# A change to a kernel

A Trainium2 kernel in Tile. Each change is traced through the code before it is run; then its result is given, and at the end why.

## The inputs

From the reference program:

~~~python
D_MODEL = 1024
BATCH = 1
SEQ = 1024
DEPTH = 2
DEC_BATCH = 1
DEC_SEQ = 64
PAST_LEN = 512
CHUNK = 64
CONV_WIDTH = 4
EPS = 1e-6
D_LRU = 512
LRU_BLOCKS = 8
LRU_BLOCK_DIM = D_LRU // LRU_BLOCKS
LRU_C = 8.0
N_ATT_HEADS = 8
N_KV_HEADS = 2
ATT_HEAD_DIM = 64
D_ATT = N_ATT_HEADS * ATT_HEAD_DIM
D_KV = N_KV_HEADS * ATT_HEAD_DIM
N_IDX_HEADS = 4
IDX_DIM = 64
TOPK_MAX = 256
Q_BLOCK = 64
NUM_BUCKETS = 32
MAX_DISTANCE = 128
SSD_HEADS = 16
SSD_HEAD_DIM = 64
D_SSD = SSD_HEADS * SSD_HEAD_DIM
SSD_GROUPS = 2
D_STATE = 128
SSD_CONV_DIM = D_SSD + 2 * SSD_GROUPS * D_STATE
SSD_CHUNK = 64
D_MIX = D_LRU + D_ATT + D_SSD
SPLITS = (D_LRU, D_LRU, D_ATT, D_KV, D_KV, D_ATT, N_IDX_HEADS * IDX_DIM, IDX_DIM, N_IDX_HEADS, D_SSD, SSD_CONV_DIM, SSD_HEADS)
D_IN_PROJ = 2 * D_LRU + 2 * D_ATT + 2 * D_KV + N_IDX_HEADS * IDX_DIM + IDX_DIM + N_IDX_HEADS + D_SSD + SSD_CONV_DIM + SSD_HEADS
kernel_name = 'hymba_lru_dsa_ssd_streaming_step'
~~~

The reference program's inputs, by name, type and shape:

~~~text
x_prompt: float32 [1, 1024, 1024]
x_sample: float32 [1, 64, 1024]
cache_att_k: float32 [2, 1, 512, 2, 64]
cache_att_v: float32 [2, 1, 512, 2, 64]
cache_idx_k: float32 [2, 1, 512, 64]
state_lru_conv: float32 [2, 1, 3, 512]
state_lru_h: float32 [2, 1, 512]
state_ssd_conv: float32 [2, 1, 3, 1536]
state_ssd_h: float32 [2, 1, 16, 64, 128]
norm_w: float32 [2, 1024]
w_in: float32 [2, 1024, 5204]
lru_conv_w: float32 [2, 4, 512]
lru_conv_b: float32 [2, 512]
lru_w_a: float32 [2, 8, 64, 64]
lru_b_a: float32 [2, 512]
lru_w_x: float32 [2, 8, 64, 64]
lru_b_x: float32 [2, 512]
lru_lambda: float32 [2, 512]
att_q_norm: float32 [2, 64]
att_k_norm: float32 [2, 64]
rel_bias: float32 [32, 8]
ssd_conv_w: float32 [2, 4, 1536]
ssd_conv_b: float32 [2, 1536]
ssd_dt_bias: float32 [2, 16]
ssd_a_log: float32 [2, 16]
ssd_d: float32 [2, 16]
ssd_norm: float32 [2, 1024]
w_out: float32 [2, 2048, 1024]
~~~

## The kernel

This version passes the check below. Parts that the changes do not touch are left out, as marked.

~~~python
import numpy as np
from contextlib import ExitStack, contextmanager
import concourse.bass as bass
import concourse.tile as tile
import concourse.bacc as _bacc
from concourse import mybir
from concourse.bass_utils import run_bass_kernel_spmd as _run
from concourse._compat import with_exitstack
F32 = mybir.dt.float32
F32R = mybir.dt.float32r
BF = mybir.dt.bfloat16
I32 = mybir.dt.int32
AF = mybir.ActivationFunctionType
OP = mybir.AluOpType
AX = mybir.AxisListType.X
PSUM = bass.MemoryType.PSUM
DRAM = bass.MemoryType.DRAM
DEPTH = 2
PLAN = ('k0 v0', 'x8 z2 x10 x0 q0 x1 x2 z3 x3 q1 x9 x11 x4 q2 x5 x6 q3 x7',
        's0 z4 s0 s0 a0 s0 z5 s0 s0 a1 s0 z6 s0 s0 a2 s0 z7 s0 s0 a3',
        's1 l0 s1 s1 g0 s1 l1 s1 s1 g1 s1 l2 s1 s1 g2 s1 l3 s1 s1 g3', '')
RATE = 1.95
RAW = 2
U1 = 1
HG = ((0, 2, 4, 5, 6), (3, 5, 7))
KV = 1
YV = (0, 2, 3, 6)
YL = (1, 5, 7)
LATE = 100
AHEAD = 100
LEAD = 200
RB = 2
G2 = 5
IZ = (1, 0, 1, 1, 1, 0, 0)
LENG = (lambda v, g: v, lambda v, g: v)
DM = 1024
TP = 1024
TS = 64
T = TP + TS
PAST = 512
NT = 9
PW = T + 3
RW = T + 6
EIN = 5204
EPS = 1e-6
KTOP = 256
KTOP_S = (PAST + TS) // 4
BIG = float(2.0 ** 100)
FILL = -3.0e38
CH = ((0, 384), (384, 768), (768, T))
O_XL, O_GL, O_Q, O_K, O_V, O_GA, O_QI, O_KI, O_Z, O_XBC, O_DT = (
    0, 512, 1024, 1536, 1664, 1792, 2304, 2560, 2628, 3652, 5188)
BUCKET_FROM = (0, 1, 2, 3, 4, 5, 6, 7, 8, 12, 16, 23, 32, 46, 64, 91)
BLOCKS = [O_KI] + [o + 128 * i for o, n in ((O_QI, 2), (O_XL, 4), (O_GL, 4), (O_Q, 4), (O_K, 1), (O_V, 1), (O_GA, 4),
                                            (O_Z, 8), (O_XBC, 12)) for i in range(n)]
P_DT, P_A, P_D, P_QK, P_ALL = 160, 176, 192, 200, 328
def bucket_table():
    t = np.zeros((32, 384), np.float32)
    for m in range(384):
        rel = m - 255
        n = abs(rel)
        b = max(i for i in range(16) if BUCKET_FROM[i] <= n) + (16 if rel > 0 else 0)
        t[b, m] -= 1.0
        t[15, m] += 1.0
    return t
def rows_of(t):
    return 128 if t < 8 else TS
def pieces(a, b):
    out = []
    if a < TP:
        out.append((a, min(b, TP), a))
    if b > TP:
        s = max(a, TP)
        out.append((s, b, s + 3))
    return out
@with_exitstack
def body(ctx, tc, I, O):
    nc = tc.nc
    V, G, S, PE, SP = nc.vector, nc.gpsimd, nc.scalar, nc.tensor, nc.sync
    def dram(x, off, ap):
        return bass.AP(tensor=x.tensor, offset=x.offset + off, ap=ap)
    def pool(stack, name, **kw):
        kw.setdefault("bufs", 1)
        if kw.get("space") != DRAM:
            kw.setdefault("reuse_waits", "tile")
        return stack.enter_context(tc.tile_pool(name=name, **kw))
    @contextmanager
    def later(n):
        at = tc.cur_priority
        tc.cur_priority = at + n
        yield
        tc.cur_priority = at
# ... lines 93 to 98 left out
    def bank(tag, bufs):
        return psum.tile([128, 512], F32, name=tag, bufs=bufs)
    def mm_bank():
        return bank("mm", 3)
    def tp_bank():
        return bank("tp", 2)
    def s1_bank():
        return bank("s1", 1)
    def s2_bank():
        return bank("s2", 2)
    it = const.tile([128, 128], I32, name="it")
    G.iota(it, pattern=[[1, 128]], base=0, channel_multiplier=-1)
    identr = const.tile([128, 128], F32R, name="identr")
    V.tensor_scalar(identr, it, 0.0, None, op0=OP.is_equal)
    ident = identr.bitcast(F32)
    triu = const.tile([128, 128], F32, name="triu")
    V.tensor_scalar(triu, it, 0.0, None, op0=OP.is_ge)
    ones = const.tile([128, 128], F32, name="ones")
# ... lines 117 to 119 left out
    kb = const.tile([128, 7], F32, name="kb")
    ka = const.tile([128, 7], F32, name="ka")
    kn = const.tile([128, 7], F32, name="kn")
# ... lines 123 to 126 left out
    biasd = drp.tile([8, 128, 384], F32, name="biasd")
    def spread_bias(p):
        tab = p.tile([32, 384], F32, name="tab")
        SP.dma_start(tab, I["bucket_table"])
        rb = p.tile([32, 8], F32, name="rb")
        SP.dma_start(rb, I["rel_bias"])
        bp = s2_bank()
        PE.matmul(bp[:8, :384], rb, tab, start=True, stop=True)
        bv = lay.tile([128, 384], F32, name="g2", bufs=G2)[:8]
        S.activation(bv, bp[:8, :384], AF.Copy)
        SP.dma_start(biasd, bv[:, None, :].to_broadcast([8, 128, 384]))
    def rsqrt(ss, n, scale, tag, rows=128):
        x = small.tile([128, n], F32, name="rs_x" + tag)
        y = small.tile([128, n], F32, name="rs_y" + tag)
        t = small.tile([128, n], F32, name="rs_t" + tag)
        sh = small.tile([128, n], I32, name="rs_s" + tag)
        x, y, t, sh = x[:rows], y[:rows], t[:rows], sh[:rows]
        V.tensor_scalar(x, ss, scale, EPS, op0=OP.mult, op1=OP.add)
        V.tensor_scalar(sh, x.bitcast(I32), 1, None, op0=OP.logical_shift_right)
        V.tensor_scalar(y.bitcast(I32), sh, -1, 0x5f3759df, op0=OP.mult, op1=OP.add)
# ... lines 147 to 151 left out
    def softplus(out, x, n, tag, sign=1.0, where=None):
        e = (where or small).tile([128, n], F32, name="sp_e" + tag, bufs=1)
        z = (where or small).tile([128, n], F32, name="sp_z" + tag, bufs=1)
        z2 = (where or small).tile([128, n], F32, name="sp_z2" + tag, bufs=1)
        q = (where or small).tile([128, n], F32, name="sp_q" + tag, bufs=1)
        S.activation(e, x, AF.Abs)
        S.activation(e, e, AF.Exp, scale=-1.0)
        V.tensor_scalar(z, e, 2.0, None, op0=OP.add)
        V.reciprocal(z, z)
        V.tensor_tensor(z, z, e, op=OP.mult)
        V.tensor_tensor(z2, z, z, op=OP.mult)
        V.tensor_scalar(q, z2, 1.0 / 17, None, op0=OP.mult)
        for i in range(7, 0, -1):
            V.scalar_tensor_tensor(q, q, 1.0 / (2 * i + 1), z2, op0=OP.add, op1=OP.mult)
        V.scalar_tensor_tensor(q, q, 1.0, z, op0=OP.add, op1=OP.mult)
        V.tensor_scalar(z, x, sign, 0.0, op0=OP.mult, op1=OP.max)
        V.scalar_tensor_tensor(out, q, 2.0, z, op0=OP.mult, op1=OP.add)
    def load(block):
        raw = wts.tile([128, 1024], F32, name="wraw", bufs=RB)
        SP.dma_start(raw, block)
        return raw
    def split(raw, eng):
        hi = wts.tile([128, 1024], F32R, name="whi")
        lo = wts.tile([128, 1024], F32R, name="wlo")
        S.activation(hi, raw, AF.Copy)
        eng.tensor_tensor(lo, raw, hi.bitcast(F32), op=OP.subtract)
        return hi.rearrange("p (k c) -> p k c", k=8), lo.rearrange("p (k c) -> p k c", k=8)
    def weights(block, eng=G):
        with tc.high_priority(offset=AHEAD):
            return split(load(block), eng)
    streams = pool(ctx, "streams", side="right")
    def stream(k):
        out = []
        for q in "hl":
            t0 = streams.tile([128, 768], F32R, name=f"st{q}{k}a")
            t1 = streams.tile([128, T - 768], F32R, name=f"st{q}{k}b")
            out.append((t0[:, 0:384], t0[:, 384:768], t1))
        return out
    def three(ps, ws, xs, ci, c0=0):
        hi, lo = ws
        for k, (xh, xl) in enumerate(xs):
            PE.matmul(ps, hi[:, k, :], xh[ci][:, c0:], start=k == 0, stop=False)
            PE.matmul(ps, hi[:, k, :], xl[ci][:, c0:], start=False, stop=False)
            PE.matmul(ps, lo[:, k, :], xh[ci][:, c0:], start=False, stop=k == len(xs) - 1)
    def steps(gen, n=None):
        for _ in gen:
            if n is not None:
                n -= 1
                if n == 0:
                    return
    xd = [drp.tile([128, T], F32, name=f"xd{d}") for d in range(8)]
    X = {}
    stX = ExitStack()
    xpool = pool(stX, "X")
    pk = [lay.tile([128, P_ALL], F32, name=f"pk{l}") for l in range(DEPTH)]
    def load_x(ci):
        a, b = CH[ci]
        for d in range(8):
            X[d, ci] = xpool.tile([128, b - a], F32, name=f"X{d}_{ci}")
            SP.dma_start(X[d, ci], I["x_t"][128 * d:128 * d + 128, a:b])
    def first_sums(ci):
        a, b = CH[ci]
        acc = xpool.tile([128, 384], F32, name="xacc", bufs=2)[:, :b - a]
        for d in range(8):
            sq = xpool.tile([128, 384], F32, name="xsq", bufs=4)[:, :b - a]
            S.activation(sq if d else acc, X[d, ci], AF.Square)
            if d:
                V.tensor_tensor(acc, acc, sq, op=OP.add)
        return token_sums(acc, ci)
    def spread(r, t0, dst):
        dg = lay.tile([128, 384], F32, name="dg")
        for t in range(t0, t0 + 3):
            n = rows_of(t)
            c = (t - t0) * 128
            V.tensor_scalar(dg[:n, c:c + n], ident[:n, :n], r[:n, t - t0:t - t0 + 1], None, op0=OP.mult)
        n = 384 if t0 < 6 else 256
        PE.matmul(dst[:, :n], ones, dg[:, :n], start=True, stop=True)
        if t0 == 6:
            PE.matmul(dst[:, 256:320], ones[:TS], dg[:TS, 256:320], start=True, stop=True)
    def token_sums(sqs, ci):
        ps = s2_bank()
# ... lines 233 to 235 left out
        ss = small.tile([128, 3], F32, name="ssg")
# ... lines 237 to 243 left out
    for l in range(DEPTH):
        L = lambda n: n + str(l)
# ... lines 246 to 250 left out
        parh = lay.tile([128, 72], F32, name="parh")
        sp4 = lay.tile([128, 8], F32, name="sp4")
        stc = lay.tile([128, 104], F32, name="stc")
        shared = lay.tile([128, 2400], F32, name="shared")
        kw_c, qi_0 = shared[:, :T], shared[:, T:2 * T]
        mask, at = [], 0
        for w in nks:
            mask.append(shared.bitcast(BF)[:, at:at + w])
            at += w
        cumd = drp.tile([16, T], F32, name=L("cumd"))
        yad = [drp.tile([128, T], F32, name=L(f"yad{i}_")) for i in range(4)]
        ybd = [drp.tile([128, T], F32, name=L(f"ybd{i}_")) for i in range(4)]
        ycd = [drp.tile([128, T], F32, name=L(f"ycd{i}_")) for i in range(8)]
        gad = drp.tile([128, 4, T], F32, name=L("gad"))
        gzd = [drp.tile([128, 4, T], F32, name=L(f"gzd{i}_")) for i in range(2)]
        xsd = [drp.tile([128, 4, PW], F32, name=L(f"xsd{i}_")) for i in range(3)]
        qnd = drp.tile([128, NT, 512], F32, name=L("qnd"))
        kvd = drp.tile([128, NT, 256], F32, name=L("kvd"))
        H = [stream(d) for d in range(8)]
        def w_in(c):
            return I["w_in"][l, BLOCKS.index(c)]
        with ExitStack() as st:
            pp = pool(st, L("par"), side="right")
            lead = []
            raws = []
            for ci, c in enumerate((O_KI, O_QI)):
                if l:
                    lead.append(weights(w_in(c), LENG[l](V, G)))
                    continue
                load_x(ci)
                if ci == 0:
                    SP.dma_start(pk[0], I["par"][0])
                raws.append(load(w_in(c)))
            if l == 0:
                load_x(2)
                SP.dma_start(pk[1], I["par"][1])
            for ci, (a, b) in enumerate(CH):
                ss = token_sums(sqs[ci], ci) if l else first_sums(ci)
                rp = s1_bank()
                spread(rsqrt(ss, 3, 1.0 / DM, "h"), 3 * ci, rp)
                if raws:
                    lead = [split(raw, V) for raw in raws]
                    raws = []
                for d in range(8):
                    hf = pp.tile([128, 384], F32, name="hf", bufs=4)
                    if (d, ci) in X:
                        x_ = X[d, ci]
                    else:
                        x_ = pp.tile([128, 384], F32, name="xin", bufs=6)
                        SP.dma_start(x_, xd[d][:, a:b])
                    V.scalar_tensor_tensor(hf[:, :b - a], x_, nw[:, d:d + 1], rp[:, :b - a],
                                           op0=OP.mult, op1=OP.mult)
                    S.activation(H[d][0][ci], hf[:, :b - a], AF.Copy)
                    (G if d % 8 in HG[l] else V).tensor_tensor(H[d][1][ci], hf[:, :b - a], H[d][0][ci].bitcast(F32),
                                                      op=OP.subtract)
                with later(LEAD):
                    for ws, dst, skip in zip(lead, (kw_c, qi_0), (0, 256)):
                        c0 = max(skip - a, 0)
                        ps = mm_bank()
                        three(ps[:, c0:b - a], ws, H, ci, c0)
                        S.activation(dst[:, a + c0:b], ps[:, c0:b - a], AF.Copy)
        X = {}
        stX.close()
        stP = ExitStack()
        one = pool(stP, L("one"))
        dt, ctk, te, dec = [one.tile([128, NT, 16], F32, name=n) for n in ("dt", "ctk", "te", "dec")]
        V.tensor_scalar(parh[:, 60:68], par[:, 132:140], 0.5, None, op0=OP.mult)
        softplus(sp4[:, 4:8], par[:, 140:144], 4, "l", sign=-1.0)
        V.tensor_scalar(sp4[:, 0:4], sp4[:, 4:8], -4.0, None, op0=OP.mult)
        V.tensor_scalar(sp4[:, 4:8], sp4[:, 4:8], 4.0, None, op0=OP.mult)
        S.activation(aneg, aneg, AF.Exp)
        V.tensor_scalar(aneg, aneg, -1.0, None, op0=OP.mult)
        V.tensor_scalar(qkw[:, 0, :], qkw[:, 0, :], -0.125, None, op0=OP.mult)
        stS = ExitStack()
        scp = pool(stS, L("sc"), side="right")
        sc = [scp.tile([128, nks[j]], F32, name=f"sc{j}") for j in range(7)]
        topk = [None]
        def projection(c, evac, skip=0):
            ws = weights(w_in(c), V if topk[0] is None else G)
            for ci, (a, b) in enumerate(CH):
                c0 = max(skip - a, 0)
                ps = mm_bank()
                three(ps[:, :b - a - c0], ws, H, ci, c0)
                evac(a + c0, b, ps)
                yield
        def project(c, evac, skip=0):
            steps(projection(c, evac, skip))
            pace()
        owed = [0.0]
        def pace():
            if topk[0] is not None:
                owed[0] += RATE
                n = int(owed[0])
                owed[0] -= n
                with later(LATE):
                    steps(topk[0], n)
        def to_row(dst):
            return lambda a, b, ps: S.activation(dst[:, a:b], ps[:, :b - a], AF.Copy)
        def to_tokens(src, dst):
            for t0, t1 in ((0, 4), (4, 8), (8, 9)):
                ps = tp_bank()
                for t in range(t0, t1):
                    n = rows_of(t)
                    PE.transpose(ps[:n, (t - t0) * 128:(t - t0 + 1) * 128], src[:, t * 128:t * 128 + n], ident)
                n = rows_of(t0)
                S.activation(dst[:n, t0:t1, :], ps[:n, :(t1 - t0) * 128].rearrange("p (t c) -> p t c", c=128), AF.Copy)
        def gate(c, out):
            def evac(a, b, ps):
                g2 = lay.tile([128, 384], F32, name="g2", bufs=G2)[:, :b - a]
                S.activation(g2, ps[:, :b - a], AF.Tanh, scale=0.5)
                V.scalar_tensor_tensor(g2, g2, 1.0, ps[:, :b - a], op0=OP.add, op1=OP.mult)
                SP.dma_start(out[:, a:b], g2)
            return projection(c, evac)
        def z_block(t):
            if t >= 4:
                return gate(O_Z + 128 * t, gzd[1][:, t - 4])
            def evac(a, b, ps):
                g2 = lay.tile([128, 384], F32, name="g2", bufs=G2)[:, :b - a]
                S.activation(g2, ps[:, :b - a], AF.Silu)
                SP.dma_start(gzd[0][:, t, a:b], g2)
            return projection(O_Z + 128 * t, evac)
        def early():
            for t in range(2):
                yield from z_block(t)
        g = nq = hl = None
        def run(plan):
            nonlocal hl
            for w in plan.split():
                kind, i = w[0], int(w[1:])
                if kind in "xX":
# ... lines 381 to 399 left out
        with ExitStack() as st:
# ... lines 401 to 403 left out
            kwt = p.tile([128, NT, 128], F32, name="kwt")
            V.memset(kwt[TS:, 8, :], 0.0)
            kist = p.tile([128, 2, TP + PAST + TS], F32R, name="kist")
# ... lines 407 to 409 left out
            pki = p.tile([128, PAST], F32, name="pki")
            SP.dma_start(pki, I["cache_idx_k"][l])
            S.activation(kist[:, 0, TP:TP + PAST], pki, AF.Copy)
            V.tensor_tensor(kist[:, 1, TP:TP + PAST], pki, kist[:, 0, TP:TP + PAST].bitcast(F32), op=OP.subtract)
            for src, n, c0, w in ((kwt[:, 0:4, 0:64], 128, 0, 4), (kwt[:, 4:8, 0:64], 128, 512, 4),
                                  (kwt[:TS, 8:9, 0:64], TS, TP + PAST, 1)):
                khl = p2.tile([128, 4, 4, 64], F32R, name="khl")
                sb = src[:, :, None, :].to_broadcast([n, w, 2, 64])
                S.activation(khl[:n, :w, 0:2, :], sb, AF.Copy)
                V.tensor_tensor(khl[:n, :w, 2:4, :], sb, khl[:n, :w, 0:2, :].bitcast(F32), op=OP.subtract)
                for part in range(2):
                    ps = tp_bank()
                    for t in range(w):
                        PE.transpose(ps[:, t * n:t * n + n].bitcast(F32R),
                                     khl[:n, t, 2 * part:2 * part + 2, :].rearrange("p a c -> p (a c)"),
                                     identr[:n, :n])
                    S.activation(kist[:, part, c0:c0 + w * n], ps[:, :w * n], AF.Copy)
            zs = early()
            def fill(n):
                if n:
                    with later(LEAD):
                        steps(zs, n)
            qi_1 = cm.tile([128, T], F32, name="cmA")
            project(O_QI + 128, to_row(qi_1), 256)
            qic = [qi_0, qi_1]
            for j, zn in zip((6, 5, 4, 3, 2, 1, 0), IZ):
                fill(zn)
                t = j + 2
                n = rows_of(t)
                ps = tp_bank()
                for i in range(2):
                    PE.transpose(ps[:n, i * 128:(i + 1) * 128], qic[i][:, t * 128:t * 128 + n], ident)
                qhl = p2.tile([128, 4, 2, 64], F32R, name="qhl")
                pv = ps[:n, :256].rearrange("p (h c) -> p h c", h=4)
                S.activation(qhl[:n, :, 0, :], pv, AF.Copy)
                V.tensor_tensor(qhl[:n, :, 1, :], pv, qhl[:n, :, 0, :].bitcast(F32), op=OP.subtract)
                ps = tp_bank()
                for h in range(4):
                    PE.transpose(ps[:, h * n:(h + 1) * n].bitcast(F32R),
                                 qhl[:n, h].rearrange("p a c -> p (a c)"), identr[:n, :n])
                qist = p2.tile([128, 4, 128], F32R, name="qist")
                S.activation(qist[:, :, :n], ps[:, :4 * n].rearrange("p (h q) -> p h q", h=4), AF.Copy)
                base = 0 if j < 6 else TP
                for c0 in range(0, nks[j], 512):
                    c1 = min(c0 + 512, nks[j])
                    for h in range(4):
                        ps = (s2_bank, mm_bank, s2_bank, s1_bank)[h]()
                        for part in range(2):
                            PE.matmul(ps[:n, :c1 - c0], qist[:, h, :n], kist[:, part, base + c0:base + c1],
                                      start=part == 0, stop=part == 1)
                        wq = kwt[:n, t, 64 + h:65 + h]
                        if h == 0:
                            V.tensor_scalar(sc[j][:n, c0:c1], ps[:n, :c1 - c0], 0.0, wq, op0=OP.max, op1=OP.mult)
                            continue
                        r = p2.tile([128, 512], F32, name="relu", bufs=3)
                        S.activation(r[:n, :c1 - c0], ps[:n, :c1 - c0], AF.Relu)
                        V.scalar_tensor_tensor(sc[j][:n, c0:c1], r[:n, :c1 - c0], wq, sc[j][:n, c0:c1],
                                               op0=OP.mult, op1=OP.add)
                if j < 6:
                    G.memset(sc[j][0:64, nks[j] - 64:nks[j]], FILL)
            V.tensor_tensor(dt, kwt[:, :, 112:128], dtb[:, None, :].to_broadcast([128, NT, 16]), op=OP.add)
            dtf = dt.rearrange("p t h -> p (t h)")
            softplus(dtf, dtf, NT * 16, "d", where=p)
            V.memset(dt[TS:, 8, :], 0.0)
            dta = p.tile([128, NT, 16], F32, name="dta")
            V.tensor_tensor(dta, dt, aneg[:, None, :].to_broadcast([128, NT, 16]), op=OP.mult)
            daf = dta.rearrange("p t h -> p (t h)")
            ps = tp_bank()
            PE.matmul(ps[:, 0:144], triu, daf, start=True, stop=True)
            PE.matmul(ps[:, 144:288], ones, daf, start=True, stop=True)
            V.tensor_copy(ctk.rearrange("p t h -> p (t h)"), ps[:, 0:144])
            tef = te.rearrange("p t h -> p (t h)")
            V.tensor_tensor(tef, ps[:, 144:288], ctk.rearrange("p t h -> p (t h)"), op=OP.subtract)
            S.activation(tef, tef, AF.Exp)
            S.activation(dec.rearrange("p t h -> p (t h)"), ps[:, 144:288], AF.Exp)
            cumt = cm.tile([128, T], F32, name="cmA")[:16]
            for t0, t1 in ((0, 4), (4, 8), (8, 9)):
                ps = tp_bank()
                w = 0
                for t in range(t0, t1):
                    n = rows_of(t)
                    PE.matmul(ps[:16, w:w + n], dta[:n, t, :], triu[:n, :n], start=True, stop=True)
                    w += n
                S.activation(cumt[:, t0 * 128:t0 * 128 + w], ps[:16, :w], AF.Copy)
            SP.dma_start(cumd, cumt)
            if l == 0:
                spread_bias(p)
        steps(zs)
        def select():
            by_act = range(3, 7)
            f = {n: scp.tile([128, 7], F32, name=n) for n in ("cnt", "kq", "lim", "sg", "thr")}
            f.update({n: scp.tile([128, 7], I32, name=n) for n in ("M", "cand", "keep", "half")})
            V.memset(f["cnt"], 0.0)
            V.memset(f["M"], 0)
            def part(j):
                return 128 if j < 6 else TS
            def col(name, j):
                return f[name][:part(j), j:j + 1]
            def count(j, thr, out, op):
                n = part(j)
                junk = scp.tile([128, 1024], BF, name="junk", bufs=2)[:n, :nks[j]]
                V.tensor_scalar(junk, sc[j][:n], thr, None, op0=op, op1=OP.add, accum_out=out)
                return junk
            def signs(j, cand, out):
                n = part(j)
                junk = scp.tile([128, 1024], BF, name="junka", bufs=2)[:n, :nks[j]]
                S.activation(junk, sc[j][:n], AF.Sign, scale=-1.0, bias=cand, accum_out=out)
            def flip(j):
                V.tensor_scalar(sc[j][:part(j)], sc[j][:part(j)], col("sg", j), None, op0=OP.mult)
            for j in range(7):
                count(j, 0.0, col("cnt", j), OP.is_ge)
            V.tensor_tensor(f["kq"], ka, kb, op=OP.add)
            V.tensor_tensor(f["sg"], f["cnt"], f["kq"], op=OP.is_ge)
            V.tensor_tensor(f["kq"], f["sg"], kb, op=OP.mult)
            V.tensor_tensor(f["kq"], f["kq"], ka, op=OP.add)
            V.tensor_scalar(f["sg"], f["sg"], 2.0, -1.0, op0=OP.mult, op1=OP.add)
            V.tensor_tensor(f["lim"], kn, f["kq"], op=OP.subtract)
            V.tensor_tensor(f["lim"][:, 3:], f["lim"][:, 3:], f["kq"][:, 3:], op=OP.subtract)
            for j in range(7):
                flip(j)
            yield
            for bit in range(30, -1, -1):
                V.tensor_scalar(f["cand"], f["M"], 1 << bit, None, op0=OP.bitwise_or)
                for j in range(7):
                    c = col("cand", j).bitcast(F32)
                    if j in by_act:
                        signs(j, c, col("cnt", j))
                    else:
                        count(j, c, col("cnt", j), OP.is_lt)
                V.tensor_tensor(f["keep"], f["cnt"], f["lim"], op=OP.is_le)
                V.copy_predicated(f["M"], f["keep"], f["cand"])
                yield
            M, half, cand, keep = [f[n][:, 3:] for n in ("M", "half", "cand", "keep")]
            V.tensor_scalar(half, M, 0xffff, None, op0=OP.bitwise_and)
            V.tensor_scalar(half, half, 1, None, op0=OP.add)
            V.tensor_scalar(cand, M, 16, None, op0=OP.logical_shift_right)
            V.tensor_scalar(keep, half, 16, None, op0=OP.logical_shift_right)
# ... lines 547 to 555 left out
            for j in range(7):
# ... lines 557 to 560 left out
                eq = scp.tile([128, 1024], BF, name="junk", bufs=2)[:n, :nks[j]]
                V.tensor_scalar(eq, sc[j][:n], thr, None, op0=OP.is_equal)
                need = small.tile([128, 1], F32, name="need")
                V.tensor_scalar(need[:n], col("cnt", j), 1.0, float(kk[j] - nks[j]), op0=OP.mult, op1=OP.add)
                V.tensor_tensor_scan(sc[j][:n], ones[:n, 0:1].to_broadcast([n, nks[j]]), eq, 0.0,
                                     op0=OP.mult, op1=OP.add)
                V.scalar_tensor_tensor(eq, sc[j][:n], need[:n], eq, op0=OP.is_le, op1=OP.mult)
                V.tensor_tensor(le, le, eq, op=OP.subtract)
                V.tensor_scalar(mask[j][:n], le, BIG, None, op0=OP.mult)
                yield
        def normed(pl, n1, n2, off, wi, dst, c0):
            cmb = pl.tile([128, NT * 128], F32, name=n1)[:, :T]
            project(off, to_row(cmb))
            qt = pl.tile([128, NT * 128], F32, name=n2).rearrange("p (t h c) -> p t h c", t=NT, h=2)
            V.memset(qt[TS:, 8], 0.0)
            qss = small.tile([128, NT, 2], F32, name="qss")
            V.memset(qss[TS:, 8], 1.0)
            for t0 in (0, 3, 6):
# ... lines 579 to 581 left out
                                 cmb[:, t * 128:t * 128 + rows_of(t)], ident)
                qsq = lay.tile([128, 384], F32, name="g2", bufs=G2).rearrange("p (t h c) -> p t h c", t=3, h=2)
                for f, e, n in ((0, 3, 128),) if t0 < 6 else ((0, 2, 128), (2, 3, TS)):
                    pv = ps[:n, f * 128:e * 128].rearrange("p (t h c) -> p t h c", h=2, c=64)
                    S.activation(qsq[:n, f:e], pv, AF.Square)
                    V.tensor_tensor(qt[:n, t0 + f:t0 + e], pv,
                                    qkw[:n, wi:wi + 1, None, :].to_broadcast([n, e - f, 2, 64]), op=OP.mult)
                    V.tensor_reduce(qss[:n, t0 + f:t0 + e], qsq[:n, f:e], axis=AX, op=OP.add)
            qr = rsqrt(qss.rearrange("p t h -> p (t h)"), 2 * NT, 1.0 / 64, "q")
            qb = qr.rearrange("p (t h) -> p t h", h=2)[:, :, :, None].to_broadcast([128, NT, 2, 64])
            (V if wi else G).tensor_tensor(qt, qt, qb, op=OP.mult)
            SP.dma_start(dst[:, :, c0:c0 + 128], qt.rearrange("p t h c -> p t (h c)"))
            return qt.rearrange("p t h c -> p t (h c)")
        def kv_out(nm, src):
            SP.dma_start(O[nm + "_p"][l, 0].rearrange("(t p) g d -> p t (g d)", p=128), src[:, 0:8, :])
            SP.dma_start(O[nm + "_s"][l, 0].rearrange("p g d -> p (g d)"), src[:TS, 8, :])
        def key_block():
            kv_out("att_k", normed(nq, "cmB", "qt", O_K, 1, kvd, 0))
        def value_block():
            cmb = nq.tile([128, NT * 128], F32, name="cmB")[:, :T]
            project(O_V, to_row(cmb))
            vt_ = nq.tile([128, NT, 128], F32, name="qt")
            to_tokens(cmb, vt_)
            kv_out("att_v", vt_)
            SP.dma_start(kvd[:, 0:8, 128:256], vt_[:, 0:8])
            SP.dma_start(kvd[:TS, 8, 128:256], vt_[:TS, 8])
        topk[0] = select()
        def ssd_inputs(g, tt):
            p = sa
            n = rows_of(tt)
            tok = tt * 128
            pad = tok + (3 if tt == 8 else 0)
            g8 = slice(8 * g, 8 * g + 8)
            xsc = p.tile([128, 4, 128], F32, name="xsc")
            SP.dma_start(xsc[:, :, :n], xsd[g][:, :, pad:pad + n])
            bc = p.tile([128, 2, 128], F32, name="bc")
            SP.dma_start(bc[:, :, :n], xsd[2][:, g:g + 3:2, pad:pad + n])
            cumB = p.tile([128, 8, 128], F32, name="cumB")
            SP.dma_start(cumB[:n, :, :n], cumd[None, g8, tok:tok + n].to_broadcast([n, 8, n]))
            eB = None
            if tt:
                eB = p.tile([128, 4, 128], F32, name="eB")
                for b in range(2):
                    SP.dma_start(eB[64 * b:64 * b + 64, :, :n],
                                 dram(cumd, (8 * g + b) * T + tok, [[0, 64], [2 * T, 4], [1, n]]))
                S.activation(eB[:, :, :n], eB[:, :, :n], AF.Exp)
            B_, C_ = bc[:, 0, :n], bc[:, 1, :n]
            ps = tp_bank()
            PE.matmul(ps[:n, :n], B_, C_, start=True, stop=True)
            PE.transpose(ps[:n, 128:256], B_, ident)
            cbm = p.tile([128, 128], F32, name="cbm")
            V.tensor_tensor(cbm[:n, :n], ps[:n, :n], triu[:n, :n], op=OP.mult)
            bt = p.tile([128, 128], F32, name="bt")
            S.activation(bt[:n], ps[:n, 128:256], AF.Copy)
            ps = tp_bank()
            for i in range(4):
                PE.transpose(ps[:n, i * 128:(i + 1) * 128], xsc[:, i, :n], ident)
            pv = ps[:n].rearrange("p (h c) -> p h c", h=8)
            xdt = p.tile([128, 8, 64], F32, name="xdt")
            V.tensor_tensor(xdt[:n], pv, dt[:n, tt, g8][:, :, None].to_broadcast([n, 8, 64]), op=OP.mult)
            xde = p.tile([128, 8, 64], F32, name="xde")
            G.tensor_tensor(xde[:n], xdt[:n], te[:n, tt, g8][:, :, None].to_broadcast([n, 8, 64]), op=OP.mult)
            G.tensor_tensor(xsc[:, :, :n], xsc[:, :, :n], dcol[:, 4 * g:4 * g + 4][:, :, None].to_broadcast([128, 4, n]),
                            op=OP.mult)
            for h in range(8):
                V.tensor_scalar(cumB[:n, h, :n], cumB[:n, h, :n], ctk[:n, tt, 8 * g + h:8 * g + h + 1], 0.0,
                                op0=OP.subtract, op1=OP.min)
            cB = cumB[:n, :, :n]
            S.activation(cB, cB, AF.Exp)
            V.tensor_tensor(cB, cB, cbm[:n, None, :n].to_broadcast([n, 8, n]), op=OP.mult)
            return xsc, C_, eB, bt, xdt, xde, cB
        def ssd(g):
            p = sa
            hT = None
            g8 = slice(8 * g, 8 * g + 8)
            order = [0, 1, 2, 3, 4, 5, 8, 6, 7]
            ready = ssd_inputs(g, 0)
            for k, tt in enumerate(order):
                ci = min(tt // 3, 2)
                a0, b0 = CH[ci]
                n = rows_of(tt)
                tok = tt * 128
                cc = tok - a0
                xsc, C_, eB, bt, xdt, xde, cB = ready
                if k + 1 < len(order):
                    ready = ssd_inputs(g, order[k + 1])
                if k % 3 == 0:
                    yC = p.tile([128, 4, 384], F32, name="yC", bufs=1)
                    sqs = p.tile([128, 384], F32, name="sqS", bufs=1)
                gz = p.tile([128, 4, 128], F32, name="gz", bufs=1)
                SP.dma_start(gz[:, :, :n], gzd[g][:, :, tok:tok + n])
                if tt == 8:
                    hp = hT
                    hT = p.tile([128, 512], F32, name="hS", bufs=1)
                    SP.dma_start(hT, I["state_ssd_h"][l, :, 512 * g:512 * g + 512])
                sps = s2_bank()
                PE.matmul(sps, bt[:n], xde[:n].rearrange("p h c -> p (h c)"), start=True, stop=True)
                hn = p.tile([128, 512], F32, name="hT", bufs=3)
                if tt == 0:
                    V.tensor_copy(hn, sps)
                else:
                    G.tensor_tensor(hn.rearrange("p (h c) -> p h c", h=8), hT.rearrange("p (h c) -> p h c", h=8),
                                    dec[:, tt, g8][:, :, None].to_broadcast([128, 8, 64]), op=OP.mult)
                    V.tensor_tensor(hn, hn, sps, op=OP.add)
                yv = yC[:, :, cc:cc + n]
                if tt:
                    yo = s2_bank().rearrange("p (i c) -> p i c", i=4)
                    for i in range(4):
                        PE.matmul(yo[:, i, :n], hT[:, 128 * i:128 * i + 128], C_, start=True, stop=True)
                    V.tensor_tensor(eB[:, :, :n], eB[:, :, :n], yo[:, :, :n], op=OP.mult)
                yd = s1_bank().rearrange("p (i c) -> p i c", i=4)
                for i in range(4):
                    for b in range(2):
                        PE.matmul(yd[64 * b:64 * b + 64, i, :n], xdt[:n, 2 * i + b, :], cB[:, 2 * i + b, :],
                                  start=True, stop=True)
                if tt:
                    V.tensor_tensor(eB[:, :, :n], eB[:, :, :n], yd[:, :, :n], op=OP.add)
                    V.tensor_tensor(yv, xsc[:, :, :n], eB[:, :, :n], op=OP.add)
                else:
                    V.tensor_tensor(yv, xsc[:, :, :n], yd[:, :, :n], op=OP.add)
                hT = hp if tt == 8 else hn
                if tt >= 7:
                    SP.dma_start(O["ssd_h_p" if tt == 7 else "ssd_h_s"][l, :, 512 * g:512 * g + 512], hn)
                V.scalar_tensor_tensor(yv, yv, (1.0, 0.5)[g], gz[:, :, :n], op0=OP.mult, op1=OP.mult)
                sq = p.tile([128, 4, 128], F32, name="sq4", bufs=1)
                S.activation(sq[:, :, :n], yv, AF.Square)
                G.tensor_tensor(sq[:, 0:2, :n], sq[:, 0:2, :n], sq[:, 2:4, :n], op=OP.add)
                G.tensor_tensor(sqs[:, cc:cc + n], sq[:, 0, :n], sq[:, 1, :n], op=OP.add)
                yield
                if k % 3 < 2:
                    continue
                w = b0 - a0
                ss = token_sums(sqs, ci)
                r = rsqrt(ss, 3, 1.0 / 512, "g")
# ... lines 716 to 722 left out
        PCH = ((0, 384), (384, 768), (768, PW))
        def conv_project(pl, off, state0, nt, t, c0, use):
            raw = pl.tile([128, RW], F32, name="raw", bufs=RAW)
# ... lines 726 to 728 left out
            def evac(a, b, ps):
                ci = at[0]
                at[0] += 1
                if ci < 2:
                    S.activation(raw[:, a + 3:b + 3], ps[:, :b - a], AF.Copy)
                else:
                    S.activation(raw[:, a + 3:TP + 3], ps[:, :TP - a], AF.Copy)
                    S.activation(raw[:, TP + 6:RW], ps[:, TP - a:b - a], AF.Copy)
                    V.tensor_copy(stc[:, c0 + t:c0 + t + 2 * nt + 1:nt], raw[:, TP:TP + 3])
                    V.tensor_copy(stc[:, c0 + 3 * nt + t:c0 + 5 * nt + t + 1:nt], raw[:, RW - 3:RW])
                use(raw[:, PCH[ci][0]:], ci)
            project(off + 128 * t, evac)
        def conv4(pl, raw, u, w, wbase, wstride, bias, spare):
            n = u.shape[-1]
            S.activation(u, raw[:, 0:n], AF.Identity, scale=w[:, wbase:wbase + 1], bias=bias)
            if spare:
                u1 = pl.tile([128, 384], F32, name="u1", bufs=U1)[:, :n]
                S.activation(u1, raw[:, 1:n + 1], AF.Copy, scale=w[:, wbase + wstride:wbase + wstride + 1])
                G.tensor_tensor(u, u, u1, op=OP.add)
            for j in range(2 if spare else 1, 4):
                V.scalar_tensor_tensor(u, raw[:, j:j + n], w[:, wbase + j * wstride:wbase + j * wstride + 1], u,
                                       op0=OP.mult, op1=OP.add)
        def xbc(t):
            def use(raw, ci):
                a, b = PCH[ci]
                u = cv.tile([128, 384], F32, name="u", bufs=3)[:, :b - a]
                conv4(cv, raw, u, par, t, 12, par[:, 48 + t:49 + t], False)
                xs = cv.tile([128, 384], F32, name="xs", bufs=3)[:, :b - a]
                S.activation(xs, u, AF.Silu)
                SP.dma_start(xsd[t // 4][:, t % 4, a:b], xs)
            conv_project(cv, O_XBC, 60, 12, t, 24, use)
        def lru(c):
            gw = lrl.tile([128, 2, 128], F32, name="gw")
            SP.dma_start(gw, I["lru_w"][l, c])
            xc = lrr.tile([128, NT * 128], F32, name="xc")[:, :PW]
            tr = lrr.tile([128, NT * 128], F32, name="tr")[:, :PW]
            ti = lrr.tile([128, NT * 128], F32, name="ti")[:, :PW]
            def use(raw, ci):
                a, b = PCH[ci]
                conv4(lrl, raw, xc[:, a:b], par, 112 + c, 4, par[:, 128 + c:129 + c], True)
                for gi, tt in enumerate((tr, ti)):
                    ps = s2_bank()
                    PE.matmul(ps[:, :b - a], gw[:, gi, :], xc[:, a:b], start=True, stop=True)
                    S.activation(tt[:, a:b], ps[:, :b - a], AF.Tanh, scale=0.5,
                                 bias=parh[:, 60 + 4 * gi + c:61 + 4 * gi + c])
            conv_project(lrl, O_XL, 148, 4, c, 0, use)
            th = lrl.tile([128, PW], F32, name="thl")
            sq = lrl.tile([128, PW], F32, name="sql")
            S.activation(th, tr, AF.Tanh, scale=sp4[:, 4 + c:5 + c], bias=sp4[:, 4 + c:5 + c])
            S.activation(tr, tr, AF.Exp, scale=sp4[:, c:c + 1], bias=sp4[:, c:c + 1])
            S.activation(sq, tr, AF.Square)
            V.scalar_tensor_tensor(sq, sq, 1.0, th, op0=OP.add, op1=OP.mult)
            S.activation(sq, sq, AF.Sqrt, scale=0.25)
            V.scalar_tensor_tensor(ti, ti, 1.0, xc, op0=OP.add, op1=OP.mult)
            V.tensor_tensor(sq, sq, ti, op=OP.mult)
# ... lines 784 to 789 left out
        def lru_gate(c, h):
            gl = lrl.tile([128, T], F32, name="gl")
            def evac(a, b, ps):
                S.activation(gl[:, a:b], ps[:, :b - a], AF.Tanh, scale=0.5)
                V.scalar_tensor_tensor(gl[:, a:b], gl[:, a:b], 1.0, ps[:, :b - a], op0=OP.add, op1=OP.mult)
            project(O_GL + 128 * c, evac)
            V.scalar_tensor_tensor(gl[:, :TP], h[:, :TP], 0.5, gl[:, :TP], op0=OP.mult, op1=OP.mult)
            V.scalar_tensor_tensor(gl[:, TP:], h[:, TP + 3:], 0.5, gl[:, TP:], op0=OP.mult, op1=OP.mult)
            SP.dma_start(yad[c], gl)
# ... lines 799 to 826 left out
        EA, EB = G, G
        def y_tile(Y, srcs, k, ci, late=False):
            a, b = CH[ci]
            if late:
                s_ = sqp.tile([128, 320], F32, name="yl", bufs=2)
            else:
                s_ = lay.tile([128, 384], F32, name="g2", bufs=G2)[:, :b - a]
            SP.dma_start(s_, srcs[k][:, a:b])
            if k % 8 in YV:
                V.tensor_copy(Y[k][0][ci], s_)
            else:
                S.activation(Y[k][0][ci], s_, AF.Copy)
            (V if k % 8 in YL else G).tensor_tensor(Y[k][1][ci], s_, Y[k][0][ci].bitcast(F32), op=OP.subtract)
        def out_proj(half, Y, chunks, done, eng=G):
            for d in range(8):
                ws = weights(I["w_out"][l, half, d], eng)
                for ci in chunks:
                    a, b = CH[ci]
                    ps = mm_bank()
                    three(ps[:, :b - a], ws, Y, ci)
                    done(d, ci, a, b, ps)
        kst = kp.tile([128, 2, 2, TP + PAST + TS], F32R, name="kst")
        vt = kp.tile([128, 13, 128], F32, name="vt")
        def near_bias(g):
            nb = kp.tile([128, 4, 256], F32, name="nb")
            SP.dma_start(nb, bass.AP(tensor=biasd.tensor, offset=biasd.offset + 4 * g * 128 * 384 + 127,
                                     ap=[[383, 128], [128 * 384, 4], [1, 256]]))
            V.tensor_scalar(nb[0:64, :, 192:256], nb[0:64, :, 192:256], BIG, None, op0=OP.add)
            return nb
# ... lines 856 to 859 left out
        kf, kc_ = [p.tile([128, 1024], F32, name="lg", bufs=8) for _ in range(2)]
# ... lines 861 to 863 left out
        ks_ = kp.tile([128, 1, 128], F32, name="ks")
        SP.dma_start(ks_[:TS, 0], kvd[:TS, 8, 0:128])
        def keys(g, t0, w):
            n = TS if t0 == 12 else 128
            kb_ = (ks_ if t0 == 12 else kf)[:n, t0 % 12:t0 % 12 + w, 64 * g:64 * g + 64][:, :, None, :].to_broadcast([n, w, 2, 64])
            khl = p.tile([128, 2, 4, 64], F32R, name="pT")
            S.activation(khl[:n, :w, 0:2, :], kb_, AF.Copy)
            V.tensor_tensor(khl[:n, :w, 2:4, :], kb_, khl[:n, :w, 0:2, :].bitcast(F32), op=OP.subtract)
            ps = tp_bank()
            kc = khl.rearrange("p t a c -> p (t a c)")
# ... lines 874 to 881 left out
        def all_keys(g):
            for t, w in ((0, 2), (2, 2), (4, 2), (6, 2), (12, 1)):
                keys(g, t, w)
            past = kc_[:, PAST * g:PAST * g + PAST]
            S.activation(kst[:, g, 0, TP:TP + PAST], past, AF.Copy)
            V.tensor_tensor(kst[:, g, 1, TP:TP + PAST], past, kst[:, g, 0, TP:TP + PAST].bitcast(F32), op=OP.subtract)
        all_keys(0)
        def reach(t):
            if t < 8:
                return 0, 128 * (t + 1), min(256, 128 * (t + 1)), (0 if t else 128)
            return TP, PAST + TS, 192, 0
        def queries(t, g):
            nq = rows_of(t)
            qn = p.tile([128, 4, 64], F32, name="qn", bufs=1)
            SP.dma_start(qn[:nq].rearrange("p h c -> p (h c)"), qnd[:nq, t, 256 * g:256 * g + 256])
            qhl = p.tile([128, 4, 2, 64], F32R, name="qhl2", bufs=1)
            S.activation(qhl[:nq, :, 0, :], qn[:nq], AF.Copy)
            V.tensor_tensor(qhl[:nq, :, 1, :], qn[:nq], qhl[:nq, :, 0, :].bitcast(F32), op=OP.subtract)
            qst = p.tile([128, 4, 128], F32R, name="qst", bufs=3)
            qf = qhl.rearrange("p h a c -> p h (a c)")
# ... lines 902 to 906 left out
        def weigh(t, g, qst):
# ... lines 908 to 910 left out
            mk = mask[t - 2] if t >= 2 else None
            parts = [(c, min(c + 512, far), False) for c in range(0, far, 512)]
            if parts and parts[-1][1] - parts[-1][0] + near <= 512:
                banks = [[x] for x in parts[:-1]] + [[parts[-1], (far, nk, True)]]
            else:
                banks = [[x] for x in parts] + [[(far, nk, True)]]
            mx = p.tile([128, 4, 4], F32, name="mx")
            sm = p.tile([128, 4], F32, name="sm")
            ri = p.tile([128, 4], F32, name="ri")
            lgs = []
            for h in range(4):
                lg = p.tile([128, 1024], F32, name="lg", bufs=8)
                lgs.append(lg)
                k_ = 0
                if mk is not None:
                    nbm = p.tile([128, 256], F32, name="nbm")
# ... lines 927 to 930 left out
                for bank_ in banks:
# ... lines 932 to 936 left out
                    for f, e, varies in bank_:
                        V.tensor_tensor_reduce(lg[:nq, f:e], ps[:nq, f - a:e - a], nbm if varies else mk[:nq, f:e], 1.0,
                                               3.0e38 if k_ == 0 else mx[:nq, h, k_ - 1:k_], OP.add, OP.min,
                                               mx[:nq, h, k_:k_ + 1])
                        k_ += 1
                S.activation(lg[:nq, :nk], lg[:nq, :nk], AF.Exp, scale=-1.0, bias=mx[:nq, h, k_ - 1:k_],
                             accum_out=sm[:nq, h:h + 1])
                V.reciprocal(ri[:nq, h:h + 1], sm[:nq, h:h + 1])
                V.tensor_scalar(lg[:nq, :nk], lg[:nq, :nk], ri[:nq, h:h + 1], None, op0=OP.mult)
            return lgs
        def values(t, g, lgs):
            nq = rows_of(t)
            nk = reach(t)[1]
            ga = p.tile([128, 2, 128], F32, name="ga", bufs=1)
# ... lines 951 to 953 left out
            for j in range(nb_):
                n = min(128, nk - 128 * j)
                ps = tp_bank()
                for i, h in enumerate((0, 2, 1, 3)):
                    PE.transpose(ps[:n, i * nq:(i + 1) * nq], lgs[h][:nq, j * 128:j * 128 + n], ident[:nq, :nq])
                pT = p.tile([128, 4, 128], F32, name="pT")
# ... lines 960 to 967 left out
        def add_x(d, ci, a, b, ps):
            xr = lay.tile([128, 384], F32, name="g2", bufs=G2)[:, :b - a]
            SP.dma_start(xr, xd[d][:, a:b] if l else I["x_t"][128 * d:128 * d + 128, a:b])
            V.tensor_tensor(xr, xr, ps[:, :b - a], op=OP.add)
            SP.dma_start(xd[d][:, a:b], xr)
# ... lines 973 to 985 left out
        Y = [stream(k) for k in range(8)]
# ... lines 987 to 992 left out
        Y = [stream(k) for k in range(8)]
        if not last:
            sqs = [sqp.tile([128, 384], F32, name=f"sqs{ci}") for ci in range(2)]
        def add_last(d, ci, a, b, ps):
            w = b - a
            if last or ci < 2:
                x_ = obp.tile([128, 384], F32, name="xl", bufs=4)[:, :w]
            else:
                x_ = xpool.tile([128, 320], F32, name=f"Xc{d}")
# ... lines 1002 to 1004 left out
            if not last:
# ... lines 1006 to 1008 left out
                else:
                    t_ = obp.tile([128, 384], F32, name="sqt", bufs=2)[:, :w]
# ... lines 1011 to 1021 left out
        if not last:
            xpool = pool(stX, L("X"))
            sqs.append(xpool.tile([128, 384], F32, name="sqs2"))
# ... lines 1025 to 1057 left out
_OUTS = [("h_t", (DM, T)), ("att_k_p", (2, 1, TP, 2, 64)), ("att_v_p", (2, 1, TP, 2, 64)), ("idx_k_p", (2, 1, TP, 64)),
         ("att_k_s", (2, 1, TS, 2, 64)), ("att_v_s", (2, 1, TS, 2, 64)), ("idx_k_s", (2, 1, TS, 64)),
         ("stc", (2, 128, 104)), ("ssd_h_p", (2, 128, 1024)), ("ssd_h_s", (2, 128, 1024))]
def unpacked(o):
    h = o["h_t"].T
    st = o["stc"].transpose(0, 2, 1)
    lc, sc_, lh = (2, 1, 3, 512), (2, 1, 3, 1536), (2, 1, 512)
    sh = lambda n: np.ascontiguousarray(o[n].transpose(0, 2, 1)).reshape(2, 1, 16, 64, 128)
    col = lambda a, b, shape: np.ascontiguousarray(st[:, a:b]).reshape(shape)
    return (np.ascontiguousarray(h[None, :TP]), np.ascontiguousarray(h[None, TP:]),
            o["att_k_p"], o["att_v_p"], o["idx_k_p"], col(0, 12, lc), col(96, 100, lh), col(24, 60, sc_), sh("ssd_h_p"),
            o["att_k_s"], o["att_v_s"], o["idx_k_s"], col(12, 24, lc), col(100, 104, lh), col(60, 96, sc_), sh("ssd_h_s"))
def kernel(**inputs):
    nc = _bacc.Bacc("TRN2", target_bir_lowering=False, num_devices=1, dynamic_dma_scratch_size=1024)
    I, arrays = {}, {}
    for n, a in packed(inputs).items():
        I[n] = nc.dram_tensor(f"in_{n}_dram", a.shape, mybir.dt.from_np(a.dtype), kind="ExternalInput").ap()
        arrays[f"in_{n}_dram"] = a
    O = {n: nc.dram_tensor(f"out_{n}_dram", s, F32, kind="ExternalOutput").ap() for n, s in _OUTS}
    with tile.TileContext(nc, schedule_with_timeline_sim=True) as tc:
        body(tc, I, O)
    r = _run(nc, [arrays], core_ids=[0])
    return unpacked({n: np.asarray(r.results[0][f"out_{n}_dram"]).reshape(s) for n, s in _OUTS})
~~~

## The check

Each version is built for the chip and then run in the instruction-level simulator with its race detector on. The run must end, and the outputs must be finite and agree with the reference within bounds. A version can fail by a data race, a semaphore race, a deadlock, NaN or inf, wrong values, a read of memory that it has not written, or a refusal by the build. The simulator fills memory that was never written with NaN and refuses most reads of bytes that still belong to an earlier tile. Tile gives a tile its slot at its first write; tiles of one tag take their slots in the order in which the code first writes them, while other ready work may be reordered; a deadlock over slots is found when the kernel is built.

## Change 1, to the kernel above

~~~diff
--- before.py
+++ after.py
@@ -643,11 +643,10 @@
             G.tensor_tensor(xde[:n], xdt[:n], te[:n, tt, g8][:, :, None].to_broadcast([n, 8, 64]), op=OP.mult)
             G.tensor_tensor(xsc[:, :, :n], xsc[:, :, :n], dcol[:, 4 * g:4 * g + 4][:, :, None].to_broadcast([128, 4, n]),
                             op=OP.mult)
+            cB = cumB[:n, :, :n]
             for h in range(8):
-                V.tensor_scalar(cumB[:n, h, :n], cumB[:n, h, :n], ctk[:n, tt, 8 * g + h:8 * g + h + 1], 0.0,
-                                op0=OP.subtract, op1=OP.min)
-            cB = cumB[:n, :, :n]
-            S.activation(cB, cB, AF.Exp)
+                S.activation(cB[:, h, :], cB[:, h, :], AF.Relu, scale=-1.0, bias=ctk[:n, tt, 8 * g + h:8 * g + h + 1])
+            S.activation(cB, cB, AF.Exp, scale=-1.0)
             V.tensor_tensor(cB, cB, cbm[:n, None, :n].to_broadcast([n, 8, n]), op=OP.mult)
             return xsc, C_, eB, bt, xdt, xde, cB
         def ssd(g):
~~~

### Trace

1. The diff has one hunk, in `ssd_inputs`. `cB = cumB[:n, :, :n]` moves above the loop. Eight `V.tensor_scalar` calls (subtract `ctk`, then min 0) become eight `S.activation` calls with `AF.Relu`, `scale=-1.0`, `bias=ctk[...]`, in place on `cB[:, h, :]`. The Exp gains `scale=-1.0`. Buffers touched: `cumB` (pool `sa`, [128, 8, 128] F32) and `ctk` (pool `one`, [128, NT, 16]). No tag, PSUM bank, DMA or shape changes.

2. Arithmetic. Before: e = exp(min(cum[q] - ctk[p], 0)). After: r = relu(-cum[q] + ctk[p]) = max(ctk - cum, 0), then exp(-r) = exp(min(cum - ctk, 0)). The Trainium skill's ScalarE page gives `out = func(scale * in + bias)`, so the sign of the bias is right: +ctk with scale -1. Trial values: cum = -3, ctk = -1 gives before exp(-2); after relu(3 - 1) = 2, exp(-2). With cum = -1, ctk = -3: before min(2, 0) = 0, giving 1; after relu(1 - 3) = 0, giving 1. These are identical up to rounding, and the affine is a single fused step, so a difference of two fp32 numbers rounds once as before.

3. Does the second sign matter for overflow? The Exp argument is -r with r >= 0, so it is at most 0. No inf can arise from finite inputs. When r is 0, -0 goes to 1 in either form.

4. Indices. `cB` is `[n, 8, n]`; `cB[:, h, :]` is `[n, n]`, equal to the old `cumB[:n, h, :n]`. The bias slice `ctk[:n, tt, 8g+h : 8g+h+1]` is `[n, 1]`. First trip: g=0, tt=0, h=0, column 0, n=128. A middle trip: g=0, tt=5, h=4, column 4. Last trip: g=1, tt=7 in `order`, h=7, column 15 of 16; for tt=8, n=64, columns 8 to 15 and rows 0 to 63. All are within bounds. Slicing a sliced access pattern by integer is also done elsewhere, for instance `qhl[:n, h]` and `sq[:, 0, :n]`.

5. Is the bias operand legal for ScalarE? The skill describes bias as an immediate or a per-partition `[128,1]` pointer; here it is F32 in SBUF starting at partition 0, as is the data. A similar form stands in `bias=parh[:, 60 + 4 * gi + c:...]` with AF.Tanh, and in `signs` with `bias=cand` over `[:part(j)]` rows, so partial-row bias is used. `AF.Relu` is used with `S.activation(r[:n, :c1 - c0], ..., AF.Relu)`. Relu is followed by `scale=-1.0` as an immediate, as in `signs`.

6. Who writes `ctk` before the read? `V.tensor_copy(ctk.rearrange("p t h -> p (t h)"), ps[:, 0:144])` fills all 128 × 144 words, before `topk[0] = select()` and any `ssd` call. The first reader on ScalarE now depends on a VectorE write; Tile tracks read-after-write from the access history and emits the wait. `one` is opened on `stP`; its closing line is left out, but `ssd_inputs` still reads `te` and `dt` from that same pool at this point in both versions, so `ctk` is live.

7. Who writes `cumB`? `SP.dma_start(cumB[:n, :, :n], cumd[None, g8, ...])` fills exactly `[:n, :, :n]`. The Relu calls read and write inside it, so no unwritten byte is touched. For tt=8 only 64 × 8 × 64 is used. The source `cumd` is written from `cumt` earlier, unchanged.

8. Same-engine ordering: eight Relu writes to `cB[:, h, :]`, then Exp on the whole `cB` by ScalarE. The Trainium skill warns that a same-engine read-after-write is not made safe by the automatic per-op DRAIN on VectorE, and the same for a ScalarE accumulator output. Does anything order the Exp after the Relus? Tile generates all semaphores from tracked overlaps; `softplus` has the same shape of chain, `S.activation(e, x, AF.Abs)` then `S.activation(e, e, AF.Exp, scale=-1.0)`. The dependency is declared through visible operands, so it is tracked. The following `V.tensor_tensor(cB, cB, cbm...)` still waits on the Exp across engines.

9. Slots and deadlock: first write of `cumB` remains the DMA; its last reader remains the yd matmul through `cB`. Removing VectorE readers only alters the release set. Could ScalarE's in-order queue form a cycle? The new calls sit right before an Exp on the same tile that already needed the DMA; they additionally need `ctk`, long done. The old Exp's wait on VectorE disappears. No new cycle appears.

10. Table sets: relu is filler in every set per the skill, so no wrong table is met. Precision: Relu is in a tight budget, comparable to the old subtraction.

11. Weighing: the riskiest new access is the ScalarE read of `ctk` as bias, closed by the full-width `V.tensor_copy(ctk...)` with tracked dependency and the identity in step 2. No fault is found; the forecast is a pass.

Verdict before the run: it passes the check (chance of passing: 96 in 100).

### Result

The version passed the check. It also gave the right result on a Trainium2 chip.

## Why change 1 passed

A near version produced NaN or inf:

~~~text
NonfiniteError: dt.float32@cumB_4469_set+128:[[1024, 128], [1, 128]]_acted has 137 nonfinite elements, 0.836181640625%
~~~

From that version to this one:

~~~diff
--- before.py
+++ after.py
@@ -314,5 +314,5 @@
         stP = ExitStack()
         one = pool(stP, L("one"))
-        dt, nctk, te, dec = [one.tile([128, NT, 16], F32, name=n) for n in ("dt", "nctk", "te", "dec")]
+        dt, ctk, te, dec = [one.tile([128, NT, 16], F32, name=n) for n in ("dt", "ctk", "te", "dec")]
         V.tensor_scalar(parh[:, 60:68], par[:, 132:140], 0.5, None, op0=OP.mult)
         softplus(sp4[:, 4:8], par[:, 140:144], 4, "l", sign=-1.0)
@@ -478,8 +478,7 @@
             PE.matmul(ps[:, 0:144], triu, daf, start=True, stop=True)
             PE.matmul(ps[:, 144:288], ones, daf, start=True, stop=True)
-            ncf = nctk.rearrange("p t h -> p (t h)")
-            V.tensor_scalar(ncf, ps[:, 0:144], -1.0, None, op0=OP.mult)
+            V.tensor_copy(ctk.rearrange("p t h -> p (t h)"), ps[:, 0:144])
             tef = te.rearrange("p t h -> p (t h)")
-            V.tensor_tensor(tef, ps[:, 144:288], ncf, op=OP.add)
+            V.tensor_tensor(tef, ps[:, 144:288], ctk.rearrange("p t h -> p (t h)"), op=OP.subtract)
             S.activation(tef, tef, AF.Exp)
             S.activation(dec.rearrange("p t h -> p (t h)"), ps[:, 144:288], AF.Exp)
@@ -647,6 +646,7 @@
             cB = cumB[:n, :, :n]
             for h in range(8):
-                S.activation(cB[:, h, :], cB[:, h, :], AF.Exp, bias=nctk[:n, tt, 8 * g + h:8 * g + h + 1])
-            V.scalar_tensor_tensor(cB, cB, 1.0, cbm[:n, None, :n].to_broadcast([n, 8, n]), op0=OP.min, op1=OP.mult)
+                S.activation(cB[:, h, :], cB[:, h, :], AF.Relu, scale=-1.0, bias=ctk[:n, tt, 8 * g + h:8 * g + h + 1])
+            S.activation(cB, cB, AF.Exp, scale=-1.0)
+            V.tensor_tensor(cB, cB, cbm[:n, None, :n].to_broadcast([n, 8, n]), op=OP.mult)
             return xsc, C_, eB, bt, xdt, xde, cB
         def ssd(g):
~~~

The exposed place is the clamp that the removed `op1=OP.min` made. `cumB` holds all n × n pairs of a token block, while only the half that `triu` keeps in `cbm` is wanted; in the other half `cum - ctk` can be large and positive. In this version `AF.Relu` with `scale=-1.0` and `bias=ctk[...]` gives max(ctk - cum, 0), so `S.activation(cB, cB, AF.Exp, scale=-1.0)` sees an argument of at most 0 and returns at most 1. The zeros of `cbm` then multiply finite numbers.

The near version ran `AF.Exp` straight on `cum - ctk` and clamped afterwards with `op0=OP.min`. The message names a slice of `cumB`, suffix `acted`, with 137 nonfinite elements. It gives 0.836181640625%, and 137 / 16384 is that figure: one 128 × 128 head slice, the output of one such Exp. The check stops at the overflow itself, before the later minimum could turn inf into 1. The deciding rule comes from the code's arithmetic and the message: clamp before the exponential. The `nctk` negation is only a sign change and likely harmless alone (not run). The chip run of this version was right; the near version on a chip is not run.

The trace in hindsight. The forecast was right. Steps 2 and 3 decided it: the Relu result is nonnegative, so "The Exp argument is -r with r >= 0, so it is at most 0", which is what the near version lacked. One detail of step 4 is false: `qhl[:n, h]` and `sq[:, 0, :n]` index tiles directly, not a sliced access pattern; the fitting precedent is `cB[:, 2 * i + b, :]` in `ssd`, so the step's conclusion holds. The count in step 6, 128 × 144, agrees with NT × 16 = 9 × 16 = 144. Step 6 rested partly on the left-out closing of `stP`, and steps 8 and 9 on Tile's tracking and on slots without a full walk of the queues; the clean run settles those doubts for this build. The last step names the `ctk` bias read as riskiest and closes it with the `ctk` write and the identity of step 2; the near version's failure points to the clamp.

To carry over. When a clamp and an exponential are rearranged across engines, check that the bound is applied to the argument before the exponential, over masked elements too, since a later minimum or zero mask comes after the overflow.
